# A change to a kernel

A Trainium2 kernel in Tile. Each change is traced through the code before it is run; then its result is given, and at the end why.

## The reference

~~~python
import jax, jax.numpy as jnp
from jax import lax
import numpy as np
D_MODEL = 1024
BATCH = 1
SEQ = 1024
DEPTH = 1
CHUNK = 64
EPS = 1e-6
GLA_HEADS = 4
GLA_DK = 128
GLA_DV = 128
GLA_LOWRANK = 16
GLA_TAU = 16.0
GLA_QK = GLA_HEADS * GLA_DK
GLA_V = GLA_HEADS * GLA_DV
SGU_GROUPS = 4
SGU_GROUP_DIM = 128
SGU_BLOCK = 128
SGU_W = SGU_GROUPS * SGU_GROUP_DIM
PEER_HEADS = 8
PEER_DKEY = 256
PEER_NKEYS = 128
PEER_TOPK = 16
PEER_EXPERTS = PEER_NKEYS * PEER_NKEYS
PEER_TOKEN_BLOCK = 128
IN_COLS = (GLA_QK, GLA_QK, GLA_V, GLA_V, GLA_LOWRANK, SGU_W, SGU_W, D_MODEL, D_MODEL)
IN_WIDTH = sum(IN_COLS)
kernel_name = "hybrid_gla_sgu_peer_block"
def rmsnorm(x, g):
    xf = x.astype(jnp.float32)
    y = xf * lax.rsqrt(jnp.mean(xf * xf, axis=-1, keepdims=True) + EPS)
    return (y * g.astype(jnp.float32)).astype(x.dtype)
def gla_branch(q, k, v, r, a_lr, w_a2, b_a, g_out):
    B, S, _ = q.shape
    NC = S // CHUNK
    f32 = jnp.float32
    qc = q.astype(f32).reshape(B, NC, CHUNK, GLA_HEADS, GLA_DK) * (GLA_DK ** -0.5)
    kc = k.astype(f32).reshape(B, NC, CHUNK, GLA_HEADS, GLA_DK)
    vc = v.astype(f32).reshape(B, NC, CHUNK, GLA_HEADS, GLA_DV)
    log_a = jax.nn.log_sigmoid((a_lr @ w_a2 + b_a).astype(f32)) / GLA_TAU
    log_a = log_a.reshape(B, NC, CHUNK, GLA_HEADS, GLA_DK)
    cum = jnp.cumsum(log_a, axis=2)
    total = cum[:, :, -1]
    k_dec = kc * jnp.exp(total[:, :, None] - cum)
    chunk_kv = jnp.einsum('bnchk,bnchv->bnhkv', k_dec, vc)
    decay = jnp.exp(total)
    def step(state, inp):
        dec, kv, qq = inp
        state = dec[..., None] * state + kv
        out = jnp.einsum('bchk,bhkv->bchv', qq, state)
        return state, out
    init = jnp.zeros((B, GLA_HEADS, GLA_DK, GLA_DV), f32)
    _, o = lax.scan(step, init, (jnp.moveaxis(decay, 1, 0), jnp.moveaxis(chunk_kv, 1, 0),
                                 jnp.moveaxis(qc, 1, 0)))
    o = jnp.moveaxis(o, 0, 1).reshape(B, S, GLA_HEADS, GLA_DV)
    o = o * lax.rsqrt(jnp.mean(o * o, axis=-1, keepdims=True) + EPS)
    o = o.reshape(B, S, GLA_V) * g_out.astype(f32)
    return (o * jax.nn.silu(r.astype(f32))).astype(q.dtype)
def sgu_branch(u, v, ln_g, ln_b, w_s, b_s):
    B, S, _ = v.shape
    f32 = jnp.float32
    vf = v.astype(f32)
    mu = jnp.mean(vf, axis=-1, keepdims=True)
    var = jnp.mean(jnp.square(vf - mu), axis=-1, keepdims=True)
    vn = (vf - mu) * lax.rsqrt(var + EPS) * ln_g.astype(f32) + ln_b.astype(f32)
    NB = S // SGU_BLOCK
    vn = vn.reshape(B, NB, SGU_BLOCK, SGU_GROUPS, SGU_GROUP_DIM)
    pos = jnp.arange(SGU_BLOCK) // CHUNK
    mask = pos[:, None] >= pos[None, :]
    w = jnp.where(mask[None], w_s.astype(f32), 0.0)
    mixed = jnp.einsum('gij,bnjgc->bnigc', w, vn) + b_s.astype(f32).T[None, None, :, :, None]
    return (u.astype(f32) * mixed.reshape(B, S, SGU_W)).astype(u.dtype)
def peer(x, w_q, sub_k1, sub_k2, expert_u, expert_v):
    B, S, D = x.shape
    T = B * S
    f32 = jnp.float32
    xt = x.reshape(T, D)
    q = (xt @ w_q).astype(f32).reshape(T, PEER_HEADS, 2, PEER_DKEY // 2)
    s1 = jnp.einsum('thd,kd->thk', q[:, :, 0], sub_k1.astype(f32))
    s2 = jnp.einsum('thd,kd->thk', q[:, :, 1], sub_k2.astype(f32))
    v1, i1 = lax.top_k(s1, PEER_TOPK)
    v2, i2 = lax.top_k(s2, PEER_TOPK)
    cand = (v1[..., :, None] + v2[..., None, :]).reshape(T, PEER_HEADS, PEER_TOPK * PEER_TOPK)
    vals, ci = lax.top_k(cand, PEER_TOPK)
    ia = ci // PEER_TOPK
    ib = ci % PEER_TOPK
    idx = jnp.take_along_axis(i1, ia, axis=-1) * PEER_NKEYS + jnp.take_along_axis(i2, ib, axis=-1)
    gates = jax.nn.softmax(vals, axis=-1)
    NBLK = T // PEER_TOKEN_BLOCK
    HK = PEER_HEADS * PEER_TOPK
    idx = idx.reshape(NBLK, PEER_TOKEN_BLOCK, HK)
    gates = gates.reshape(NBLK, PEER_TOKEN_BLOCK, HK)
    xb = xt.reshape(NBLK, PEER_TOKEN_BLOCK, D)
    def block(args):
        xx, ii, gg = args
        u = expert_u[ii]
        h = jnp.einsum('tkd,td->tk', u, xx).astype(f32)
        a = (jax.nn.gelu(h) * gg).astype(x.dtype)
        return jnp.einsum('tk,tkd->td', a, expert_v[ii])
    out = lax.map(block, (xb, idx, gates))
    return out.reshape(B, S, D)
def setup_inputs(seed: int = 0) -> dict:
    key = jax.random.key(seed)
    ks = jax.random.split(key, 24)
    f32 = jnp.float32
    L, D = DEPTH, D_MODEL
    nrm = lambda k, shape, scale: jax.random.normal(k, shape, f32) * scale
    return {
        "x": jax.random.normal(ks[0], (BATCH, SEQ, D), f32),
        "norm1_g": 1.0 + nrm(ks[1], (L, D), 0.02),
        "w_in": nrm(ks[2], (L, D, IN_WIDTH), D ** -0.5),
        "w_gate_up": nrm(ks[3], (L, GLA_LOWRANK, GLA_QK), GLA_LOWRANK ** -0.5),
        "b_gate": 1.0 + nrm(ks[4], (L, GLA_QK), 0.1),
        "gla_norm_g": 1.0 + nrm(ks[5], (L, GLA_V), 0.02),
        "sgu_ln_g": 1.0 + nrm(ks[6], (L, SGU_W), 0.02),
        "sgu_ln_b": nrm(ks[7], (L, SGU_W), 0.02),
        "sgu_w": nrm(ks[8], (L, SGU_GROUPS, SGU_BLOCK, SGU_BLOCK), 0.5 * SGU_BLOCK ** -0.5),
        "sgu_b": 1.0 + nrm(ks[9], (L, SGU_GROUPS, SGU_BLOCK), 0.02),
        "w_branch_a": nrm(ks[10], (L, GLA_V, D), GLA_V ** -0.5),
        "w_branch_b": nrm(ks[11], (L, SGU_W, D), SGU_W ** -0.5),
        "w_out": nrm(ks[12], (L, D, D), D ** -0.5),
        "norm2_g": 1.0 + nrm(ks[13], (L, D), 0.02),
        "peer_wq": nrm(ks[14], (L, D, PEER_HEADS * PEER_DKEY), D ** -0.5),
        "peer_k1": nrm(ks[15], (L, PEER_NKEYS, PEER_DKEY // 2), (PEER_DKEY // 2) ** -0.5),
        "peer_k2": nrm(ks[16], (L, PEER_NKEYS, PEER_DKEY // 2), (PEER_DKEY // 2) ** -0.5),
        "peer_u": nrm(ks[17], (L, PEER_EXPERTS, D), D ** -0.5),
        "peer_v": nrm(ks[18], (L, PEER_EXPERTS, D), PEER_HEADS ** -0.5),
        "final_g": 1.0 + nrm(ks[19], (D,), 0.02),
    }
def reference(x, norm1_g, w_in, w_gate_up, b_gate, gla_norm_g, sgu_ln_g, sgu_ln_b, sgu_w, sgu_b,
              w_branch_a, w_branch_b, w_out, norm2_g, peer_wq, peer_k1, peer_k2, peer_u, peer_v,
              final_g):
    offs = np.cumsum(IN_COLS)[:-1].tolist()
    h = x
    for l in range(DEPTH):
        n1 = rmsnorm(h, norm1_g[l])
        proj = n1 @ w_in[l]
        q, k, v, r, a_lr, su, sv, ga, gb = jnp.split(proj, offs, axis=-1)
        y_a = gla_branch(q, k, v, r, a_lr, w_gate_up[l], b_gate[l], gla_norm_g[l])
        su = jax.nn.gelu(su)
        sv = jax.nn.gelu(sv)
        y_b = sgu_branch(su, sv, sgu_ln_g[l], sgu_ln_b[l], sgu_w[l], sgu_b[l])
        merged = (jax.nn.sigmoid(ga) * (y_a @ w_branch_a[l])
                  + jax.nn.sigmoid(gb) * (y_b @ w_branch_b[l]))
        h = h + merged @ w_out[l]
        n2 = rmsnorm(h, norm2_g[l])
        h = h + peer(n2, peer_wq[l], peer_k1[l], peer_k2[l], peer_u[l], peer_v[l])
    return rmsnorm(h, final_g)
_drawn_inputs = setup_inputs
def setup_inputs(seed=0):
    import zlib
    import numpy as np
    out = dict(_drawn_inputs(seed))
    spreads = {}
    factors = {'gla_norm_g': 64.664,
     'sgu_ln_g': 140.776,
     'sgu_ln_b': 138.804,
     'sgu_b': 65.345,
     'final_g': 22.737,
     'norm2_g': 20.09}
    for name, (base, spread) in spreads.items():
        noise = np.random.default_rng([zlib.crc32(name.encode()), seed]).standard_normal(out[name].shape)
        drawn = base * np.exp(spread * noise) if base else spread * noise
        out[name] = __import__('jax').numpy.asarray(drawn.astype(out[name].dtype))
    for name, factor in factors.items():
        out[name] = (out[name] * factor).astype(out[name].dtype)
    return out
~~~

## The kernel

This version passes the check below.

~~~python
from contextlib import ExitStack
import concourse.bass as bass
import concourse.tile as tile
from concourse import mybir
from concourse.masks import make_identity
from concourse._compat import with_exitstack
F32 = mybir.dt.float32
F32R = mybir.dt.float32r
BF16 = mybir.dt.bfloat16
I32 = mybir.dt.int32
U32 = mybir.dt.uint32
AF = mybir.ActivationFunctionType
ALU = mybir.AluOpType
AX = mybir.AxisListType
PSUM = bass.MemoryType.PSUM
DRAM = bass.MemoryType.DRAM
P = 128
T = 1024
D = 1024
DC = D // P
NBLK = T // P
EPS = 1e-6
HEADS = 8
TOPK = 16
HK = HEADS * TOPK
NEG = -3.0e38
GROUPS = ((3, "d"), (2, "d"), (3, "g"))
GI = 3
GVB = 8
RATE_TOPK = 0.8
RATE_SCAT = 0.9
RATE_GATHER = 0.85
RECTS = ((0, 1, 16), (1, 1, 8), (2, 2, 5), (4, 4, 3), (8, 8, 1))
NCAND = sum(na * nb for _, na, nb in RECTS)
CH_SV, CH_K, CH_V, CH_R, CH_SU, CH_Q, CH_GA, CH_GB = 0, 4, 8, 12, 16, 20, 24, 32
@with_exitstack
def block_kernel(ctx: ExitStack, tc: tile.TileContext, a, out):
    nc = tc.nc
    kinds = [k for n, k in GROUPS for _ in range(n)]
    DB = [b for b in range(NBLK) if kinds[b] == "d"]
    GB = [b for b in range(NBLK) if kinds[b] == "g"]
    NB = len(DB)
    TB = NB * P
    const = ctx.enter_context(tc.tile_pool(name="const", bufs=1))
    keep = ctx.enter_context(tc.tile_pool(name="keep", bufs=1))
    tk = ctx.enter_context(tc.tile_pool(name="tk", bufs=1))
    dram = ctx.enter_context(tc.tile_pool(name="dram", bufs=1, space=DRAM))
    pmm = ctx.enter_context(tc.tile_pool(name="pmm", bufs=4, space=PSUM))
    psm = ctx.enter_context(tc.tile_pool(name="psm", bufs=2, space=PSUM))
    pgv = ctx.enter_context(tc.tile_pool(name="pgv", bufs=1, space=PSUM))
    fx0 = ctx.enter_context(ExitStack())
    fr = fx0.enter_context(tc.tile_pool(name="fr", bufs=1))
    ident = const.tile([P, P], F32, name="ident")
    make_identity(nc, ident)
    eps_t = const.tile([P, 1], F32, name="eps_t")
    nc.vector.memset(eps_t, EPS)
    iota_f = const.tile([P, P], F32, name="iota_f")
    nc.gpsimd.iota(iota_f, pattern=[[1, P]], base=0, channel_multiplier=0,
                   allow_small_or_imprecise_dtypes=True)
    h_d = [dram.tile([P, D], F32, name=f"h_d{b}") for b in range(NBLK)]
    n2_d = [dram.tile([P, D], F32, name=f"n2_d{b}") for b in range(NBLK)]
    s_d = [dram.tile([P, 2 * HEADS, P], F32, name=f"s_d{b}") for b in range(NBLK)]
    idx_f, gate = {}, {}
    for b in range(NBLK):
        idx_f[b] = (fr if b in DB else keep).tile([P, HK], F32, name=f"idx_f{b}")
        gate[b] = keep.tile([P, HK], F32, name=f"gate{b}")
    g_d = {b: dram.tile([P * P, P], F32, name=f"g_d{b}") for b in DB}
    col = const.tile([P, 1], F32, name="col")
    nc.gpsimd.iota(col, pattern=[[0, 1]], base=0, channel_multiplier=1, allow_small_or_imprecise_dtypes=True)
    zero = fr.tile([P, D], F32, name="zero")
    nc.vector.memset(zero, 0.0)
    state0 = fr.tile([P, 4, P], F32, name="state", tag="state", bufs=2)
    nc.vector.memset(state0, 0.0)
    S = {"state": state0}
    def mm_ps(name):
        t = pmm.tile([P, 512], F32, name=name, tag="mm")
        return t
    def sm_ps(name):
        t = psm.tile([P, 512], F32, name=name, tag="sm")
        return t
    def rstd_of(pool, ss, scale, n, name):
        v = pool.tile([P, n], F32, name=name + "v", tag=name + "v", bufs=2)
        nc.vector.tensor_scalar(v, ss, scale, EPS, op0=ALU.mult, op1=ALU.add)
        s = pool.tile([P, n], F32, name=name + "s", tag=name + "s", bufs=2)
        nc.scalar.activation(s, v, AF.Sqrt)
        r = pool.tile([P, n], F32, name=name + "r", tag=name + "r", bufs=2)
        nc.vector.reciprocal(r, s)
        q = pool.tile([P, n], F32, name=name + "q", tag=name + "q", bufs=2)
        nc.vector.tensor_tensor(q, r, r, op=ALU.mult)
        nc.vector.tensor_tensor(q, q, v, op=ALU.mult)
        nc.vector.tensor_scalar(q, q, -0.5, 1.5, op0=ALU.mult, op1=ALU.add)
        nc.vector.tensor_tensor(r, r, q, op=ALU.mult)
        return r
    def rms_rows(pool, x, g, o, name):
        ss = pool.tile([P, 1], F32, name=name + "ss", tag=name + "ss", bufs=2)
        nc.scalar.activation(o, x, AF.Square, accum_out=ss)
        r = rstd_of(pool, ss, 1.0 / D, 1, name)
        nc.vector.scalar_tensor_tensor(o, x, r, g, op0=ALU.mult, op1=ALU.mult)
    def transpose_split(src, hi, lo, nch):
        for c0 in range(0, nch, 4):
            ps = sm_ps("tp")
            for c in range(4):
                nc.tensor.transpose(ps[:, c * P:(c + 1) * P], src[:, (c0 + c) * P:(c0 + c + 1) * P], ident)
            pv = ps.rearrange("p (c t) -> p c t", c=4)
            nc.scalar.activation(hi[:, c0:c0 + 4, :], pv, AF.Copy)
            nc.vector.tensor_tensor(lo[:, c0:c0 + 4, :], pv, hi[:, c0:c0 + 4, :].bitcast(F32), op=ALU.subtract)
    def bcast_row(pool, src, n, name, tag=None):
        t = pool.tile([P, n], F32, name=name, tag=tag or name)
        nc.sync.dma_start(t, src.to_broadcast([P, n]))
        return t
    kT = const.tile([P, 2, P], F32, name="kT")
    nc.sync.dma_start(kT, a["kT"])
    wga = fr.tile([17, 512], F32, name="wga")
    nc.sync.dma_start(wga, a["w_ga"])
    mask = fr.tile([P, P], F32, name="mask")
    dif = fr.tile([P, P], F32, name="dif")
    nc.gpsimd.iota(dif, pattern=[[-1, P]], base=0, channel_multiplier=1,
                   allow_small_or_imprecise_dtypes=True)
    nc.vector.tensor_scalar(mask, dif, 0.0, None, op0=ALU.is_gt)
    nc.vector.memset(mask[64:128, 0:64], 0.0)
    ind = fr.tile([P, 2], F32, name="ind")
    nc.vector.memset(ind, 0.0)
    nc.vector.memset(ind[0:64, 0:1], 1.0)
    nc.vector.memset(ind[64:128, 1:2], 1.0)
    def front(g0, nb, pump):
        TG = nb * P
        with ExitStack() as fx:
            fp = fx.enter_context(tc.tile_pool(name=f"fp{g0}", bufs=1))
            wp = fx.enter_context(tc.tile_pool(name=f"wp{g0}", bufs=2))
            wk = fx.enter_context(tc.tile_pool(name=f"wk{g0}", bufs=2))
            def load_w(src, c0, n):
                hi = wp.tile([P, DC, n * P], F32R, name="whi", tag="whi")
                lo = wp.tile([P, DC, n * P], F32R, name="wlo", tag="wlo")
                for j in range(n):
                    raw = wp.tile([P, DC, P], F32, name="wraw", tag="wraw", bufs=2)
                    nc.sync.dma_start(raw, src[c0 + j])
                    sl = slice(j * P, (j + 1) * P)
                    nc.scalar.activation(hi[:, :, sl], raw, AF.Copy)
                    nc.vector.tensor_tensor(lo[:, :, sl], raw, hi[:, :, sl].bitcast(F32), op=ALU.subtract)
                return hi, lo
            def mm3(ps, lh, ll, rh, rl, n, first=True, last=True):
                for c in range(n):
                    nc.tensor.matmul(ps, lh(c), rh(c), start=first and c == 0, stop=False)
                    nc.tensor.matmul(ps, lh(c), rl(c), start=False, stop=False)
                    nc.tensor.matmul(ps, ll(c), rh(c), start=False, stop=last and c == n - 1)
            g1 = bcast_row(fp, a["g1"], D, "g1", tag="grow")
            nh = fp.tile([P, DC, TG], F32R, name="nh", tag="nh")
            nl = fp.tile([P, DC, TG], F32R, name="nl", tag="nl")
            for b in range(nb):
                xr = wk.tile([P, D], F32, name="xr", tag="row", bufs=3)
                nc.sync.dma_start(xr, a["x"][(g0 + b) * P:(g0 + b + 1) * P, :])
                n1 = wk.tile([P, D], F32, name="n1", tag="row", bufs=3)
                rms_rows(wk, xr, g1, n1, "r1")
                bl = slice(b * P, (b + 1) * P)
                transpose_split(n1, nh[:, :, bl], nl[:, :, bl], DC)
            def proj_nat(c0, evac):
                for half in range(2):
                    hi, lo = load_w(a["wt"], c0 + 2 * half, 2)
                    for b in range(nb):
                        bl = slice(b * P, (b + 1) * P)
                        ps = mm_ps("pn")
                        mm3(ps[:, :256], lambda c: nh[:, c, bl], lambda c: nl[:, c, bl],
                            lambda c: hi[:, c, :], lambda c: lo[:, c, :], DC)
                        evac(b, half, ps[:, :256])
            def proj_tr(src, c0, n, evac, mh=None, ml=None):
                mh, ml = (nh, nl) if mh is None else (mh, ml)
                for c2 in range(0, n, 2):
                    hi, lo = load_w(src, c0 + c2, 2)
                    for j in range(2):
                        sl = slice(j * P, (j + 1) * P)
                        ps = mm_ps("pt")
                        mm3(ps[:, :TG], lambda c: hi[:, c, sl], lambda c: lo[:, c, sl],
                            lambda c: mh[:, c, :], lambda c: ml[:, c, :], DC)
                        evac(c2 + j, ps[:, :TG])
            ybh = fp.tile([P, 4, TG], F32R, name="ybh", tag="ya")
            ybl = fp.tile([P, 4, TG], F32R, name="ybl", tag="yb")
            yah = fp.tile([P, 4, TG], F32R, name="yah", tag="yc")
            yal = fp.tile([P, 4, TG], F32R, name="yal", tag="yd")
            with tc.tile_pool(name=f"sg{g0}", bufs=1) as sg:
                bs = sg.tile([1, 512], F32, name="bs")
                nc.sync.dma_start(bs, a["sgu_b"])
                wsp = sg.tile([P, 4, P], F32, name="wsp")
                nc.sync.dma_start(wsp, a["sgu_wT"])
                nc.vector.memset(wsp[64:128, :, 0:64], 0.0)
                ones1 = sg.tile([1, P], F32, name="ones1")
                nc.vector.memset(ones1, 1.0)
                lng = bcast_row(sg, a["ln_g"], 512, "lng")
                lnb = bcast_row(sg, a["ln_b"], 512, "lnb")
                sv = [sg.tile([P, 512], F32, name=f"sv{b}") for b in range(nb)]
                proj_nat(CH_SV, lambda b, half, ps: nc.scalar.activation(
                    sv[b][:, half * 256:(half + 1) * 256], ps, AF.Gelu_apprx_tanh))
                su = sg.tile([P, 4, TG], F32, name="su")
                proj_tr(a["wt"], CH_SU, 4, lambda c, ps: nc.scalar.activation(
                    su[:, c, :], ps, AF.Gelu_apprx_tanh))
                for b in range(nb):
                    st = wk.tile([P, 6], F32, name="st", tag="st")
                    nc.vector.bn_stats(st, sv[b])
                    mv = wk.tile([P, 2], F32, name="mv", tag="mv")
                    nc.vector.bn_aggr(mv, st)
                    r = rstd_of(wk, mv[:, 1:2], 1.0, 1, "rv")
                    vn = wk.tile([P, 512], F32, name="vn", tag="w5", bufs=3)
                    nc.vector.tensor_scalar(vn, sv[b], mv[:, 0:1], r, op0=ALU.subtract, op1=ALU.mult)
                    nc.vector.tensor_tensor(vn, vn, lng, op=ALU.mult)
                    nc.vector.tensor_tensor(vn, vn, lnb, op=ALU.add)
                    ps = sm_ps("mix")
                    nc.tensor.matmul(ps, ones1, bs, start=True, stop=False)
                    for g in range(4):
                        nc.tensor.matmul(ps[:, g * P:(g + 1) * P], vn[:, g * P:(g + 1) * P], wsp[:, g, :],
                                         start=False, stop=g == 3)
                    bl = slice(b * P, (b + 1) * P)
                    yb = wk.tile([P, 4, P], F32, name="yb", tag="w5", bufs=3)
                    nc.vector.tensor_tensor(yb, ps.rearrange("p (g t) -> p g t", g=4), su[:, :, bl], op=ALU.mult)
                    nc.scalar.activation(ybh[:, :, bl], yb, AF.Copy)
                    nc.vector.tensor_tensor(ybl[:, :, bl], yb, ybh[:, :, bl].bitcast(F32), op=ALU.subtract)
                    pump(6)
            with tc.tile_pool(name=f"gl{g0}", bufs=1) as gl:
                gout = bcast_row(gl, a["gla_g"], 512, "gout")
                nc.vector.tensor_scalar(gout, gout, 0.5, None, op0=ALU.mult)
                alr = gl.tile([17, TG], F32, name="alr")
                nc.vector.memset(alr, 1.0)
                wal = gl.tile([P, DC, 16], F32, name="wal")
                nc.sync.dma_start(wal, a["walr"])
                wah = wp.tile([P, DC, P], F32R, name="wah", tag="whi")
                wall = wp.tile([P, DC, P], F32R, name="wall", tag="wlo")
                nc.scalar.activation(wah, nh[:, :, 0:P].bitcast(F32), AF.Copy, scale=0.0)
                nc.scalar.activation(wall, nh[:, :, 0:P].bitcast(F32), AF.Copy, scale=0.0)
                nc.scalar.activation(wah[:, :, 0:16], wal, AF.Copy)
                nc.vector.tensor_tensor(wall[:, :, 0:16], wal, wah[:, :, 0:16].bitcast(F32), op=ALU.subtract)
                ps = mm_ps("pa")
                mm3(ps[:, :TG], lambda c: wah[:, c, :], lambda c: wall[:, c, :],
                    lambda c: nh[:, c, :], lambda c: nl[:, c, :], DC)
                nc.scalar.activation(alr[0:16, :], ps[0:16, :TG], AF.Copy)
                qT = gl.tile([P, 4, TG], F32, name="qT")
                proj_tr(a["wt"], CH_Q, 4, lambda c, ps: nc.scalar.activation(
                    qT[:, c, :], ps, AF.Copy, scale=float(P) ** -0.5))
                kn = [gl.tile([P, 512], F32, name=f"kn{b}") for b in range(nb)]
                vv = [gl.tile([P, 512], F32, name=f"vv{b}") for b in range(nb)]
                rs = [gl.tile([P, 512], F32, name=f"rs{b}") for b in range(nb)]
                proj_nat(CH_K, lambda b, half, ps: nc.scalar.activation(
                    kn[b][:, half * 256:(half + 1) * 256], ps, AF.Copy))
                proj_nat(CH_V, lambda b, half, ps: nc.scalar.activation(
                    vv[b][:, half * 256:(half + 1) * 256], ps, AF.Copy))
                def r_evac(b, half, ps):
                    sl = slice(half * 256, (half + 1) * 256)
                    th = wk.tile([P, 256], F32, name="th", tag="th")
                    nc.scalar.activation(th, ps, AF.Tanh, scale=0.5)
                    nc.vector.scalar_tensor_tensor(rs[b][:, sl], th, 1.0, ps, op0=ALU.add, op1=ALU.mult)
                    nc.vector.tensor_tensor(rs[b][:, sl], rs[b][:, sl], gout[:, sl], op=ALU.mult)
                proj_nat(CH_R, r_evac)
                for b in range(nb):
                    bl = slice(b * P, (b + 1) * P)
                    zp = sm_ps("zp")
                    nc.tensor.matmul(zp, alr[:, bl], wga, start=True, stop=True)
                    la = wk.tile([P, 512], F32, name="la", tag="w5", bufs=3)
                    nc.scalar.activation(la, zp, AF.Abs)
                    nc.scalar.activation(la, la, AF.Exp, scale=-1.0)
                    nc.scalar.activation(la, la, AF.Ln, bias=1.0)
                    nc.vector.scalar_tensor_tensor(la, zp, 0.0, la, op0=ALU.min, op1=ALU.subtract)
                    sp = sm_ps("sp")
                    nc.tensor.matmul(sp, mask, la, start=True, stop=True)
                    kd = wk.tile([P, 512], F32, name="kd", tag="w5", bufs=3)
                    nc.scalar.activation(kd, sp, AF.Exp, scale=1.0 / 16.0)
                    nc.vector.tensor_tensor(kd, kd, kn[b], op=ALU.mult)
                    tp = sm_ps("tot")
                    for h in range(4):
                        nc.tensor.matmul(tp[:, h * 2:h * 2 + 2], la[:, h * P:(h + 1) * P], ind,
                                         start=True, stop=True)
                    dec = wk.tile([P, 8], F32, name="dec", tag="dec")
                    nc.scalar.activation(dec, tp[:, 0:8], AF.Exp, scale=1.0 / 16.0)
                    op = sm_ps("op")
                    for ch in range(2):
                        c64 = slice(ch * 64, ch * 64 + 64)
                        kv = sm_ps("kv")
                        for h in range(4):
                            nc.tensor.matmul(kv[:, h * P:(h + 1) * P], kd[c64, h * P:(h + 1) * P],
                                             vv[b][c64, h * P:(h + 1) * P], start=True, stop=True)
                        new = fr.tile([P, 4, P], F32, name="state", tag="state", bufs=2)
                        for h in range(4):
                            nc.vector.scalar_tensor_tensor(new[:, h, :], S["state"][:, h, :],
                                                           dec[:, h * 2 + ch:h * 2 + ch + 1],
                                                           kv[:, h * P:(h + 1) * P], op0=ALU.mult, op1=ALU.add)
                        S["state"] = new
                        for h in range(4):
                            nc.tensor.matmul(op[c64, h * P:(h + 1) * P],
                                             qT[:, h, b * P + ch * 64:b * P + ch * 64 + 64], new[:, h, :],
                                             start=True, stop=True)
                    ss = wk.tile([P, 4], F32, name="oss", tag="oss")
                    ya = wk.tile([P, 512], F32, name="ya", tag="w5", bufs=3)
                    for h in range(4):
                        nc.scalar.activation(ya[:, h * P:(h + 1) * P], op[:, h * P:(h + 1) * P], AF.Square,
                                             accum_out=ss[:, h:h + 1])
                    r = rstd_of(wk, ss, 1.0 / P, 4, "ro")
                    for h in range(4):
                        hs = slice(h * P, (h + 1) * P)
                        nc.vector.scalar_tensor_tensor(ya[:, hs], op[:, hs], r[:, h:h + 1], rs[b][:, hs],
                                                       op0=ALU.mult, op1=ALU.mult)
                    transpose_split(ya, yah[:, :, bl], yal[:, :, bl], 4)
                    pump(6)
            with tc.tile_pool(name=f"mg{g0}", bufs=1) as mg:
                mh = mg.tile([P, DC, TG], F32R, name="mh")
                ml = mg.tile([P, DC, TG], F32R, name="ml")
                for c2 in range(0, DC, 2):
                    tgs = {}
                    for br, base in ((0, CH_GA), (1, CH_GB)):
                        wh, wl = load_w(a["wt"], base + c2, 2)
                        for j in range(2):
                            sl = slice(j * P, (j + 1) * P)
                            pg = mm_ps("pg")
                            mm3(pg[:, :TG], lambda c: wh[:, c, sl], lambda c: wl[:, c, sl],
                                lambda c: nh[:, c, :], lambda c: nl[:, c, :], DC)
                            tg = wk.tile([P, TG], F32, name="tg", tag="tg", bufs=5)
                            nc.scalar.activation(tg, pg[:, :TG], AF.Tanh, scale=0.5)
                            tgs[br, j] = tg
                    wh, wl = load_w(a["wab"], c2, 2)
                    for j in range(2):
                        sl = slice(j * P, (j + 1) * P)
                        for br, yh, yl in ((0, yah, yal), (1, ybh, ybl)):
                            pb = mm_ps("pb")
                            mm3(pb[:, :TG], lambda c: wh[:, br * 4 + c, sl], lambda c: wl[:, br * 4 + c, sl],
                                lambda c: yh[:, c, :], lambda c: yl[:, c, :], 4)
                            tg = tgs[br, j]
                            nc.vector.scalar_tensor_tensor(tg, tg, 1.0, pb[:, :TG], op0=ALU.add, op1=ALU.mult)
                        u0, u1 = tgs[0, j], tgs[1, j]
                        nc.vector.tensor_tensor(u0, u0, u1, op=ALU.add)
                        nc.scalar.activation(mh[:, c2 + j, :], u0, AF.Copy)
                        nc.vector.tensor_tensor(ml[:, c2 + j, :], u0, mh[:, c2 + j, :].bitcast(F32),
                                                op=ALU.subtract)
                    pump(6)
                ht = [fp.tile([P, D], F32, name=f"ht{b}", tag="y" + "abc"[b]) for b in range(nb)]
                for b in range(nb):
                    nc.sync.dma_start(ht[b], a["x"][(g0 + b) * P:(g0 + b + 1) * P, :])
                for q4 in range(4):
                    hi, lo = load_w(a["wo"], 2 * q4, 2)
                    sl = slice(q4 * 256, (q4 + 1) * 256)
                    for b in range(nb):
                        bl = slice(b * P, (b + 1) * P)
                        ps = mm_ps("po")
                        mm3(ps[:, :256], lambda c: mh[:, c, bl], lambda c: ml[:, c, bl],
                            lambda c: hi[:, c, :], lambda c: lo[:, c, :], DC)
                        nc.vector.scalar_tensor_tensor(ht[b][:, sl], ps[:, :256], 0.5, ht[b][:, sl],
                                                       op0=ALU.mult, op1=ALU.add)
                g2 = bcast_row(fp, a["g2"], D, "g2", tag="grow")
                n2h = fp.tile([P, DC, TG], F32R, name="n2h", tag="nh")
                n2l = fp.tile([P, DC, TG], F32R, name="n2l", tag="nl")
                for b in range(nb):
                    bl = slice(b * P, (b + 1) * P)
                    nc.sync.dma_start(h_d[g0 + b], ht[b])
                    n2 = wk.tile([P, D], F32, name="n2", tag="row", bufs=3)
                    rms_rows(wk, ht[b], g2, n2, "r2")
                    nc.sync.dma_start(n2_d[g0 + b], n2)
                    transpose_split(n2, n2h[:, :, bl], n2l[:, :, bl], DC)
            def q_evac(c, ps):
                h, half = divmod(c, 2)
                qp = wk.tile([P, TG], F32, name="qp", tag="tg", bufs=5)
                nc.scalar.activation(qp, ps, AF.Copy)
                sps = sm_ps("sps")
                for b in range(nb):
                    nc.tensor.matmul(sps[:, b * P:(b + 1) * P], qp[:, b * P:(b + 1) * P], kT[:, half, :],
                                     start=True, stop=True)
                sc = wk.tile([P, nb, P], F32, name="sc", tag="tg", bufs=5)
                nc.scalar.activation(sc, sps[:, :TG].rearrange("p (b k) -> p b k", b=nb), AF.Copy)
                for b in range(nb):
                    nc.sync.dma_start(s_d[g0 + b][:, c, :], sc[:, b, :])
                pump(3)
            proj_tr(a["wq"], 0, 2 * HEADS, q_evac, n2h, n2l)
    def top16(v, ix, s):
        n = s.shape[-1]
        nc.vector.max(v[:, 0:8], s)
        nc.vector.max_index(ix[:, 0:8], v[:, 0:8], s)
        s2 = tk.tile([P, P], F32, name="s2")
        nc.vector.match_replace(out=s2[:, :n], in_to_replace=v[:, 0:8], in_values=s, imm_value=NEG)
        nc.vector.max(v[:, 8:16], s2[:, :n])
        nc.vector.max_index(ix[:, 8:16], v[:, 8:16], s2[:, :n])
    def topk_steps(b):
        vals = tk.tile([P, HK], F32, name="vals")
        for h in range(HEADS):
            s = tk.tile([P, 2, P], F32, name="s")
            nc.sync.dma_start(s, s_d[b][:, 2 * h:2 * h + 2, :])
            v = tk.tile([P, 2, TOPK], F32, name="v")
            ix = tk.tile([P, 2, TOPK], U32, name="ix")
            for half in range(2):
                top16(v[:, half, :], ix[:, half, :], s[:, half, :])
            x = tk.tile([P, 2, TOPK], F32, name="xf")
            nc.vector.tensor_scalar(x[:, 0, :], ix[:, 0, :], 128.0, None, op0=ALU.mult)
            nc.vector.tensor_copy(x[:, 1, :], ix[:, 1, :])
            cd = tk.tile([P, NCAND], F32, name="cd")
            ci = tk.tile([P, NCAND], F32, name="ci")
            o = 0
            for a0, na, nbb in RECTS:
                for dst, p in ((cd, v), (ci, x)):
                    sh = [P, na, nbb]
                    nc.vector.tensor_tensor(
                        dst[:, o:o + na * nbb].rearrange("p (i j) -> p i j", i=na),
                        p[:, 0, a0:a0 + na].unsqueeze(2).to_broadcast(sh),
                        p[:, 1, 0:nbb].unsqueeze(1).to_broadcast(sh), op=ALU.add)
                o += na * nbb
            yield 2.5
            pos = tk.tile([P, TOPK], U32, name="pos")
            top16(vals[:, h * TOPK:(h + 1) * TOPK], pos, cd)
            pf = tk.tile([P, TOPK], F32, name="pf")
            nc.vector.tensor_copy(pf, pos)
            for k in range(TOPK):
                junk = tk.tile([P, NCAND], F32, name="junk")
                nc.vector.scalar_tensor_tensor(
                    junk, iota_f[:, :NCAND], pf[:, k:k + 1], ci, op0=ALU.is_equal,
                    op1=ALU.mult, accum_out=idx_f[b][:, h * TOPK + k:h * TOPK + k + 1])
            yield 2.5
        g = gate[b].rearrange("p (h k) -> p h k", h=HEADS)
        vb = vals.rearrange("p (h k) -> p h k", h=HEADS)
        nc.vector.tensor_tensor(g, vb, vb[:, :, 0:1].to_broadcast([P, HEADS, TOPK]), op=ALU.subtract)
        nc.scalar.activation(gate[b], gate[b], AF.Exp)
        sm = tk.tile([P, HEADS], F32, name="sm")
        nc.vector.tensor_reduce(sm, g, axis=AX.X, op=ALU.add)
        rc = tk.tile([P, HEADS], F32, name="rc")
        nc.vector.reciprocal(rc, sm)
        nc.vector.tensor_tensor(g, g, rc.unsqueeze(2).to_broadcast([P, HEADS, TOPK]), op=ALU.mult)
        yield 1.0
    def zero_fill():
        for b in DB:
            gv = g_d[b].rearrange("(p r) t -> p (r t)", p=P)
            for q in range(4):
                n = P * P // 4
                nc.sync.dma_start(gv[:, q * n:(q + 1) * n].rearrange("p (r e) -> p r e", e=D),
                                  zero.unsqueeze(1).to_broadcast([P, n // D, D]))
    def scatter_steps(b):
        sx = keep.tile([P, HK], I32, name="sx", tag="sx", bufs=NB)
        nc.vector.tensor_scalar(sx, idx_f[b], float(P), col, op0=ALU.mult, op1=ALU.add)
        for k in range(HK):
            nc.gpsimd.indirect_dma_start(out=g_d[b].rearrange("e (t o) -> (e t) o", o=1),
                                         out_offset=bass.IndirectOffsetOnAxis(ap=sx[:, k:k + 1], axis=0),
                                         in_=gate[b][:, k:k + 1], in_offset=None, compute_op=ALU.add)
            yield 1.05
    def finish(pool, b, acc, fg):
        o = pool.tile([P, D], F32, name="fo", tag="fo", bufs=2)
        rms_rows(pool, acc, fg, o, "rf")
        nc.sync.dma_start(out[b * P:(b + 1) * P, :], o)
    def gather_steps(gat):
        ws = {}
        wz = [gat.tile([P, 4, 64], F32, name=f"wz{r}") for r in range(2)]
        for r in range(2):
            nc.vector.memset(wz[r], 0.0)
        def u_steps(b):
            ii = gat.tile([P, HK], I32, name="ii", bufs=2)
            nc.vector.tensor_copy(ii, idx_f[b])
            n2 = gat.tile([P, D], F32, name="gn2")
            nc.sync.dma_start(n2, n2_d[b])
            hv = gat.tile([P, HK], F32, name="hv")
            for k in range(HK):
                u = gat.tile([P, D], F32, name="gu", bufs=3)
                nc.gpsimd.indirect_dma_start(out=u, out_offset=None, in_=a["pu"],
                                             in_offset=bass.IndirectOffsetOnAxis(ap=ii[:, k:k + 1], axis=0))
                nc.vector.scalar_tensor_tensor(u, u, 1.0, n2, op0=ALU.mult, op1=ALU.mult,
                                               accum_out=hv[:, k:k + 1])
                yield 1.46
            w = gat.tile([P, HK], F32, name="w")
            nc.scalar.activation(w, hv, AF.Gelu_apprx_tanh)
            nc.vector.tensor_tensor(w, w, gate[b], op=ALU.mult)
            tp = sm_ps("wtp")
            nc.tensor.transpose(tp[:, 0:P], idx_f[b], ident)
            nc.tensor.transpose(tp[:, P:2 * P], w, ident)
            iT = gat.tile([P, P], I32, name="iT", bufs=2)
            nc.scalar.activation(iT, tp[:, 0:P], AF.Copy)
            wT = gat.tile([P, 32, 4], F32, name="wT", bufs=2)
            nc.scalar.activation(wT.rearrange("p t g -> p g t"), tp[:, P:2 * P].rearrange("p (g t) -> p g t", g=4),
                                 AF.Copy)
            ws[b] = (iT, wT)
            yield 0
        def v_steps(b):
            iT, wT = ws[b]
            acc = pgv.tile([P, 2, 512], F32, name="gacc")
            def products(r, vs):
                z = wz[r % 2]
                nc.scalar.activation(z[:, :, 31:32], wT[:, r, :].unsqueeze(2), AF.Copy)
                for dh in range(2):
                    for g in range(4):
                        nc.tensor.matmul(acc[32 * g:32 * g + 32, dh, :], z[:, g, 31 - r:63 - r],
                                         vs[g][:, dh * 512:(dh + 1) * 512], start=r == 0, stop=r == 31,
                                         tile_position=(0, 32 * g))
            prev = None
            for r in range(32):
                vs = []
                for g in range(4):
                    v = gat.tile([P, D], F32, name="gv", bufs=GVB)
                    t = 32 * g + r
                    nc.gpsimd.indirect_dma_start(out=v, out_offset=None, in_=a["pv"],
                                                 in_offset=bass.IndirectOffsetOnAxis(ap=iT[:, t:t + 1], axis=0))
                    vs.append(v)
                    yield 1.46
                if prev is not None:
                    products(r - 1, prev)
                prev = vs
            products(31, prev)
            yield 0
            res = gat.tile([P, D], F32, name="gres", tag="gu", bufs=3)
            nc.sync.dma_start(res, h_d[b])
            nc.vector.tensor_tensor(res, res, acc.rearrange("p a d -> p (a d)"), op=ALU.add)
            nc.sync.dma_start(h_d[b], res)
            yield 0
        def tu_steps(b):
            yield from topk_steps(b)
            yield from u_steps(b)
        yield from tu_steps(GB[0])
        for b in GB:
            its = [v_steps(b)] + ([tu_steps(b + 1)] if b + 1 in GB else [])
            while its:
                for it in list(its):
                    try:
                        yield next(it)
                    except StopIteration:
                        its.remove(it)
    queues = []
    class Queue:
        def __init__(self, rate, turns=False):
            self.its, self.rate, self.credit, self.turns = [], rate, 0.0, turns
            queues.append(self)
        def run(self, us):
            self.credit = min(self.credit, 0.0) + us * self.rate if not self.its else self.credit + us * self.rate
            while self.its and self.credit > 0:
                c = next(self.its[0], None)
                if c is None:
                    self.its.pop(0)
                else:
                    self.credit -= c
                    if self.turns:
                        self.its.append(self.its.pop(0))
    def pump(us):
        for q in queues:
            q.run(us)
    def drain():
        while any(q.its for q in queues):
            pump(10.0)
    def dense(pump):
        TP = TB // 2 if TB > 512 else TB
        NP = TB // TP
        with tc.tile_pool(name="dn", bufs=1) as dn:
            nh = dn.tile([P, DC, TB], F32R, name="dnh")
            nl = dn.tile([P, DC, TB], F32R, name="dnl")
            acc = [dn.tile([P, D], F32, name=f"dacc{b}") for b in range(NB)]
            for bb in range(NB):
                n2 = dn.tile([P, D], F32, name="dn2", tag="raw", bufs=3)
                nc.sync.dma_start(n2, n2_d[DB[bb]])
                bl = slice(bb * P, (bb + 1) * P)
                transpose_split(n2, nh[:, :, bl], nl[:, :, bl], DC)
                nc.sync.dma_start(acc[bb], h_d[DB[bb]])
            def split(dst, src):
                raw = dn.tile([P, D], F32, name="raw", tag="raw", bufs=3)
                nc.sync.dma_start(raw, src)
                hi = dn.tile([P, D], F32R, name=dst + "h", tag=dst + "h", bufs=2 if dst == "u" else GI)
                lo = dn.tile([P, D], F32R, name=dst + "l", tag=dst + "l", bufs=2 if dst == "u" else GI)
                nc.scalar.activation(hi, raw, AF.Copy)
                nc.vector.tensor_tensor(lo, raw, hi.bitcast(F32), op=ALU.subtract)
                return hi, lo
            def h_phase(i, G):
                uh, ul = split("u", a["ut"][i])
                A = dn.tile([P, TB], F32, name="A", bufs=1)
                ah = dn.tile([P, TB], F32R, name="ah", bufs=GI + 1)
                al = dn.tile([P, TB], F32R, name="al", bufs=GI + 1)
                for p in range(NP):
                    ts_ = slice(p * TP, (p + 1) * TP)
                    ps = mm_ps("hp")
                    for c in range(DC):
                        cs = slice(c * P, (c + 1) * P)
                        nc.tensor.matmul(ps[:, :TP], uh[:, cs], nh[:, c, ts_], start=c == 0, stop=False)
                        nc.tensor.matmul(ps[:, :TP], uh[:, cs], nl[:, c, ts_], start=False, stop=False)
                        nc.tensor.matmul(ps[:, :TP], ul[:, cs], nh[:, c, ts_], start=False, stop=c == DC - 1)
                    nc.scalar.activation(A[:, ts_], ps[:, :TP], AF.Gelu_apprx_tanh)
                Av = A.rearrange("p (s t) -> p s t", t=P)
                nc.vector.tensor_tensor(Av, Av, G, op=ALU.mult)
                nc.scalar.activation(ah, A, AF.Copy)
                nc.vector.tensor_tensor(al, A, ah.bitcast(F32), op=ALU.subtract)
                pump(6.5)
                return ah, al
            def v_phase(group):
                for b in range(NB):
                    bl = slice(b * P, (b + 1) * P)
                    for dh in range(2):
                        ds_ = slice(dh * 512, (dh + 1) * 512)
                        ps = mm_ps("vp")
                        n = len(group)
                        for x, (ah, al, vh, vl) in enumerate(group):
                            nc.tensor.matmul(ps, ah[:, bl], vh[:, ds_], start=x == 0, stop=False)
                            nc.tensor.matmul(ps, ah[:, bl], vl[:, ds_], start=False, stop=False)
                            nc.tensor.matmul(ps, al[:, bl], vh[:, ds_], start=False, stop=x == n - 1)
                        nc.vector.tensor_tensor(acc[b][:, ds_], acc[b][:, ds_], ps, op=ALU.add)
            prev, cur = None, []
            for i in range(P):
                G = dn.tile([P, NB, P], F32, name="G", bufs=2)
                for s in range(NB):
                    nc.sync.dma_start(G[:, s], g_d[DB[s]][i * P:(i + 1) * P, :])
                ah, al = h_phase(i, G)
                if not cur and prev is not None:
                    v_phase(prev)
                vh, vl = split("v", a["pv"][i * P:(i + 1) * P, :])
                cur.append((ah, al, vh, vl))
                if len(cur) == GI or i == P - 1:
                    prev, cur = cur, []
                pump(6.5)
            v_phase(prev)
            for b in range(NB):
                nc.sync.dma_start(h_d[DB[b]], acc[b])
    def topk_then_scatter(bs):
        for b in bs:
            yield from topk_steps(b)
            q_scat.its.append(scatter_steps(b))
    q_topk, q_scat, q_gat = Queue(RATE_TOPK), Queue(RATE_SCAT, turns=True), Queue(RATE_GATHER)
    g0 = 0
    for nb, kind in GROUPS:
        front(g0, nb, pump)
        if g0 == 0:
            zero_fill()
        if kind == "d":
            q_topk.its.append(topk_then_scatter(range(g0, g0 + nb)))
        g0 += nb
    drain()
    fx0.close()
    with tc.tile_pool(name="gat", bufs=1) as gat:
        q_gat.its.append(gather_steps(gat))
        dense(pump)
        drain()
    with tc.tile_pool(name="fin", bufs=2) as fin:
        fg = bcast_row(fin, a["gf"], D, "fg")
        for b in DB + GB:
            x = fin.tile([P, D], F32, name="fx")
            nc.sync.dma_start(x, h_d[b])
            finish(fin, b, x, fg)
def layouts(i):
    import numpy as np
    def c(x):
        return np.ascontiguousarray(x)
    def chunks(w):
        n = w.shape[1] // P
        return c(w.reshape(DC, P, n, P).transpose(2, 1, 0, 3))
    r = {k: np.asarray(v) for k, v in i.items()}
    w = r["w_in"][0]
    q, k, v, rr, al, su, sv, ga, gb = np.split(w, np.cumsum([512, 512, 512, 512, 16, 512, 512, 1024])[:8], axis=1)
    wt = chunks(np.concatenate([sv, k, v, rr, su, q, ga, gb], axis=1))
    wab = np.concatenate([r["w_branch_a"][0], r["w_branch_b"][0]], axis=0)
    u = r["peer_u"][0]
    return {
        "x": c(r["x"][0]),
        "wt": wt,
        "walr": c(al.reshape(DC, P, 16).transpose(1, 0, 2)),
        "w_ga": c(np.concatenate([r["w_gate_up"][0], r["b_gate"]], axis=0)),
        "wab": chunks(wab),
        "wo": chunks(r["w_out"][0]),
        "wq": chunks(r["peer_wq"][0]),
        "kT": c(np.stack([r["peer_k1"][0].T, r["peer_k2"][0].T], axis=1)),
        "g1": c(r["norm1_g"]),
        "g2": c(r["norm2_g"]),
        "gf": c(r["final_g"][None]),
        "ln_g": c(r["sgu_ln_g"]),
        "ln_b": c(r["sgu_ln_b"]),
        "gla_g": c(r["gla_norm_g"]),
        "sgu_b": c(r["sgu_b"][0].reshape(1, 512)),
        "sgu_wT": c(r["sgu_w"][0].transpose(2, 0, 1)),
        "ut": c(u.reshape(P, P, DC, P).transpose(0, 3, 2, 1)),
        "pu": c(u),
        "pv": c(r["peer_v"][0]),
    }
def kernel(**inputs):
    import concourse.bacc as bacc
    from concourse.bass_utils import run_bass_kernel_spmd
    nc = bacc.Bacc("TRN2", target_bir_lowering=False, num_devices=1)
    arrays, args = {}, {}
    for name, x in layouts(inputs).items():
        arrays["in_" + name] = x
        args[name] = nc.dram_tensor("in_" + name, x.shape, mybir.dt.from_np(x.dtype), kind="ExternalInput").ap()
    y = nc.dram_tensor("out_y", (T, D), F32, kind="ExternalOutput").ap()
    with tile.TileContext(nc) as tc:
        block_kernel(tc, args, y)
    r = run_bass_kernel_spmd(nc, [arrays], core_ids=[0])
    return r.results[0]["out_y"].reshape(1, T, D)
~~~

## The check

Each version is built for the chip and then run in the instruction-level simulator with its race detector on. The run must end, and the outputs must be finite and agree with the reference within bounds. A version can fail by a data race, a semaphore race, a deadlock, NaN or inf, wrong values, a read of memory that it has not written, or a refusal by the build. The simulator fills memory that was never written with NaN and refuses most reads of bytes that still belong to an earlier tile. Tile gives a tile its slot at its first write; tiles of one tag take their slots in the order in which the code first writes them, while other ready work may be reordered; a deadlock over slots is found when the kernel is built.

## Change 1, to the kernel above

~~~diff
--- before.py
+++ after.py
@@ -24,11 +24,12 @@
 TOPK = 16
 HK = HEADS * TOPK
 NEG = -3.0e38
-GROUPS = ((3, "d"), (2, "d"), (3, "g"))
+GROUPS = ("ddd", "ddg", "gg")
+HEAD = 24
 GI = 3
-GVB = 8
+GVB = 7
 RATE_TOPK = 0.8
-RATE_SCAT = 0.9
+RATE_SCAT = 2.0
 RATE_GATHER = 0.85
 RECTS = ((0, 1, 16), (1, 1, 8), (2, 2, 5), (4, 4, 3), (8, 8, 1))
 NCAND = sum(na * nb for _, na, nb in RECTS)
@@ -36,7 +37,7 @@
 @with_exitstack
 def block_kernel(ctx: ExitStack, tc: tile.TileContext, a, out):
     nc = tc.nc
-    kinds = [k for n, k in GROUPS for _ in range(n)]
+    kinds = "".join(GROUPS)
     DB = [b for b in range(NBLK) if kinds[b] == "d"]
     GB = [b for b in range(NBLK) if kinds[b] == "g"]
     NB = len(DB)
@@ -529,7 +530,7 @@
     def drain():
         while any(q.its for q in queues):
             pump(10.0)
-    def dense(pump):
+    def dense(pump, q_scat):
         TP = TB // 2 if TB > 512 else TB
         NP = TB // TP
         with tc.tile_pool(name="dn", bufs=1) as dn:
@@ -550,11 +551,10 @@
                 nc.scalar.activation(hi, raw, AF.Copy)
                 nc.vector.tensor_tensor(lo, raw, hi.bitcast(F32), op=ALU.subtract)
                 return hi, lo
-            def h_phase(i, G):
+            a_d = [dram.tile([P, TB], F32, name=f"a_d{i}") for i in range(HEAD)]
+            def h_phase(i):
                 uh, ul = split("u", a["ut"][i])
-                A = dn.tile([P, TB], F32, name="A", bufs=1)
-                ah = dn.tile([P, TB], F32R, name="ah", bufs=GI + 1)
-                al = dn.tile([P, TB], F32R, name="al", bufs=GI + 1)
+                A = dn.tile([P, TB], F32, name="A", bufs=2)
                 for p in range(NP):
                     ts_ = slice(p * TP, (p + 1) * TP)
                     ps = mm_ps("hp")
@@ -564,11 +564,17 @@
                         nc.tensor.matmul(ps[:, :TP], uh[:, cs], nl[:, c, ts_], start=False, stop=False)
                         nc.tensor.matmul(ps[:, :TP], ul[:, cs], nh[:, c, ts_], start=False, stop=c == DC - 1)
                     nc.scalar.activation(A[:, ts_], ps[:, :TP], AF.Gelu_apprx_tanh)
-                Av = A.rearrange("p (s t) -> p s t", t=P)
-                nc.vector.tensor_tensor(Av, Av, G, op=ALU.mult)
+                pump(6.5)
+                return A
+            def gated(i, A):
+                G = dn.tile([P, NB, P], F32, name="G", bufs=2)
+                for s in range(NB):
+                    nc.sync.dma_start(G[:, s], g_d[DB[s]][i * P:(i + 1) * P, :])
+                ah = dn.tile([P, TB], F32R, name="ah", bufs=GI + 1)
+                al = dn.tile([P, TB], F32R, name="al", bufs=GI + 1)
+                nc.vector.tensor_tensor(A, A, G.rearrange("p s t -> p (s t)"), op=ALU.mult)
                 nc.scalar.activation(ah, A, AF.Copy)
                 nc.vector.tensor_tensor(al, A, ah.bitcast(F32), op=ALU.subtract)
-                pump(6.5)
                 return ah, al
             def v_phase(group):
                 for b in range(NB):
@@ -582,12 +588,18 @@
                             nc.tensor.matmul(ps, ah[:, bl], vl[:, ds_], start=False, stop=False)
                             nc.tensor.matmul(ps, al[:, bl], vh[:, ds_], start=False, stop=x == n - 1)
                         nc.vector.tensor_tensor(acc[b][:, ds_], acc[b][:, ds_], ps, op=ALU.add)
+            for i in range(HEAD):
+                nc.sync.dma_start(a_d[i], h_phase(i))
+            while q_scat.its:
+                q_scat.run(10.0)
             prev, cur = None, []
             for i in range(P):
-                G = dn.tile([P, NB, P], F32, name="G", bufs=2)
-                for s in range(NB):
-                    nc.sync.dma_start(G[:, s], g_d[DB[s]][i * P:(i + 1) * P, :])
-                ah, al = h_phase(i, G)
+                if i < HEAD:
+                    A = dn.tile([P, TB], F32, name="A", bufs=2)
+                    nc.sync.dma_start(A, a_d[i])
+                else:
+                    A = h_phase(i)
+                ah, al = gated(i, A)
                 if not cur and prev is not None:
                     v_phase(prev)
                 vh, vl = split("v", a["pv"][i * P:(i + 1) * P, :])
@@ -604,18 +616,19 @@
             q_scat.its.append(scatter_steps(b))
     q_topk, q_scat, q_gat = Queue(RATE_TOPK), Queue(RATE_SCAT, turns=True), Queue(RATE_GATHER)
     g0 = 0
-    for nb, kind in GROUPS:
+    for ks in GROUPS:
+        nb = len(ks)
         front(g0, nb, pump)
         if g0 == 0:
             zero_fill()
-        if kind == "d":
-            q_topk.its.append(topk_then_scatter(range(g0, g0 + nb)))
+        q_topk.its.append(topk_then_scatter([b for b in range(g0, g0 + nb) if b in DB]))
         g0 += nb
-    drain()
+    while q_topk.its:
+        pump(10.0)
     fx0.close()
     with tc.tile_pool(name="gat", bufs=1) as gat:
         q_gat.its.append(gather_steps(gat))
-        dense(pump)
+        dense(pump, q_scat)
         drain()
     with tc.tile_pool(name="fin", bufs=2) as fin:
         fg = bcast_row(fin, a["gf"], D, "fg")
~~~

### Trace

1. The diff, hunk by hunk.
 - Constants: `GROUPS` becomes `("ddd", "ddg", "gg")`, with `HEAD = 24`, `GVB` 8→7 and `RATE_SCAT` 0.9→2.0.
 - `kinds = "".join(GROUPS)`.
 - `dense` takes `q_scat`.
 - 24 new DRAM tiles `a_d{i}`. `h_phase` loses `G`, `ah`, `al`, and tag `A` goes to 2 bufs.
 - `gated` takes over the `G` loads, the gate multiply and the split.
 - `dense` runs 24 `h_phase` calls first, storing `A` to `a_d`; it then runs `q_scat` until empty, and the main loop reloads `A` for i < 24.
 - The driver queues top-k only for blocks in `DB`, and waits for `q_topk` alone before `fx0.close()`.

2. Block sets. `kinds` is "dddddggg", so DB = 0..4, GB = 5..7, NB = 5, TB = 640, the same sets as before. The fronts run with (g0, nb) = (0,3), (3,3), (6,2). For nb = 3, TG = 384, within a 512-column bank; for nb = 2, TG = 256. `"y" + "abc"[b]` covers b ≤ 2. Pool names `fp0`, `fp3`, `fp6` stay distinct. The widest front is still nb = 3, which the g0 = 0 front already had next to `fr`, `keep` and `tk`. Closed.

3. Top-k order. `topk_steps(b)` reads `s_d[b]`, and its queue entry is appended after the front that writes `s_d[b]`. The second list is [3, 4] and the third is empty. Block 5 gets its top-k through `tu_steps(GB[0])`, later than `front(3)`. An empty list makes a generator whose `next` gives None, so it is popped. `idx_f` for GB lives in `keep`. Closed.

4. Does a scatter read `idx_f` after `fr` has closed? `idx_f[b]` for DB is in `fr`, and `scatter_steps` is lazy: its `sx` multiply-add is traced only at its first `next`. `drain()` used to finish every scatter before `fx0.close()`; now only `q_topk` must be empty.
 - The last scatter (b = 4) is appended inside `q_topk.run`. `pump` visits `q_topk` before `q_scat`, since `queues` follows construction order.
 - The third, empty generator is appended after `front(6)`, so `q_topk.its` is non-empty and at least one `pump(10.0)` runs. In the pump that empties the list, `q_scat` runs afterwards with 20 credits added to a balance above −1.05: at least 18 steps at 1.05.
 - `turns=True` rotates after each step, and at most five generators exist, so every one is entered within five steps.
 All five `sx` writes are therefore traced before the close. `sx` sits in `keep` with 5 bufs for 5 blocks; later scatter steps read only `sx` and `gate` (both `keep`) and `g_d`. `zero`, also in `fr`, is read by `zero_fill`, traced after the first front. Its readers hold its bytes until their DMAs finish, as Tile tracks releases.

5. Does `G` read `g_d` before all scatters are traced? The first `gated` call comes after `while q_scat.its: q_scat.run(10.0)`. Each run adds 20 credits, and an exhausted generator is popped, so the loop ends with all 5 × 128 scatters traced. Nobody appends to `q_scat` afterwards, because `q_topk` is empty. The Trainium skill's DMA page warns that an accumulating DMA beside another access of the same bytes loses writes unless the earlier one's semaphore is waited for. Here `g_d[b]` is a Tile DRAM tile; `zero_fill`, scatters and `G` loads appear in that order on it, so Tile places the waits. Values are complete at the read.

6. `a_d` and `A`. For i = 0: `h_phase(0)` writes both halves of `A` (columns 0:320 and 320:640, TP = 320), and the DMA stores [128, 640]. i = 2 takes the slot of i = 0 after that store. Last head trip: i = 23. The main loop at i = 0 writes `A` by loading `a_d[0]`, fully written; the load of a Tile DRAM tile waits for its store. At i = 24, `h_phase(24)` computes `A` directly. i = 127 does the same, and the `i == P - 1` branch leaves a last group of two (126, 127) for the final `v_phase`. Every `a_d` index 0..23 is stored once and loaded once.

7. `gated` operands. `A` is F32 [128, 640]; `G` is [128, 5, 128] whole, so `"p s t -> p (s t)"` gives 640 contiguous columns, in the same s-major order as the columns of `nh`. Both operands and the in-place output are SBUF tiles at partition 0. `ah` and `al` keep 4 bufs: three of `prev` plus the first of the new group, before `v_phase(prev)` is traced. `vh`/`vl` with 3 come after it. The order matches before.

8. `GVB` = 7: can the gather block itself? At trip r the four `gv` gathers are traced before `products(r - 1, prev)`. For r = 1, tiles 0..3 (r = 0) and 4..6 fill seven slots; the eighth must take tile 0's slot, whose reader `products(0, ...)` comes later in the code. Does `products(0)` need the eighth gather? It reads `wz[0]`, `wT` and gathers 0..3, and writes `acc`; none depends on the eighth. Since other ready work may be reordered past the blocked first write, its matmuls are scheduled, tile 0 is released and the gather proceeds. Middle, r = 16: same pattern, `wz[1]` waiting only for `products(13)`. Across blocks, `products(0)` of b + 1 needs `acc`, freed by `res + acc` of b. That needs `products(31)` and one `gu` slot, whose earlier users are gathers and multiplies and, for b = 6, block 5's `res` tile; none of them touches `gv`. No cycle appears; the cost is lost overlap.

9. Space and PSUM. Tag `A` grows by 640 × 4 = 2560 bytes; `gv` shrinks by 1024 × 4 = 4096 bytes. Net −1536 bytes while `gat` and `dn` are live together. `pmm` 4 + `psm` 2 + `pgv` 2 = 8 banks, unchanged.

10. New concurrency: scatters and the gather queue both issue from GpSimd during the head phase. Scatters touch `g_d`; gathers read `a["pu"]` and `a["pv"]` and write `gat` tiles. `tk` tiles are used by `gather_steps` only after `q_topk` emptied. The memory is disjoint, and the final `drain()` still finishes `q_gat` before `gat` closes.

11. Weighing. The riskiest access is the read of `idx_f` in `fr` by the last `sx`; the rotating queue plus the closing `pump(10.0)` settles it. Next is the seven-slot `gv` ring, which relies on later ready matmuls going ahead. The arithmetic is unchanged, so a pass is forecast, with slot deadlock as the main remaining doubt.

Verdict before the run: it passes the check (chance of passing: 86 in 100).

### Result

The version passed the check.

## Why change 1 passed

A near version gave wrong values:

~~~text
output 0 (1, 1024, 1024): relative error 7.066e-02 (under 2e-2 is asked for); farthest at (0, 467, 327): 0.04648037999868393 for 37.369598388671875
~~~

From that version to this one:

~~~diff
--- before.py
+++ after.py
@@ -30,5 +30,5 @@
 GVB = 7
 RATE_TOPK = 0.8
-RATE_SCAT = 0.9
+RATE_SCAT = 2.0
 RATE_GATHER = 0.85
 RECTS = ((0, 1, 16), (1, 1, 8), (2, 2, 5), (4, 4, 3), (8, 8, 1))
@@ -531,5 +531,5 @@
         while any(q.its for q in queues):
             pump(10.0)
-    def dense(pump):
+    def dense(pump, q_scat):
         TP = TB // 2 if TB > 512 else TB
         NP = TB // TP
@@ -591,4 +591,6 @@
             for i in range(HEAD):
                 nc.sync.dma_start(a_d[i], h_phase(i))
+            while q_scat.its:
+                q_scat.run(10.0)
             prev, cur = None, []
             for i in range(P):
@@ -627,5 +629,5 @@
     with tc.tile_pool(name="gat", bufs=1) as gat:
         q_gat.its.append(gather_steps(gat))
-        dense(pump)
+        dense(pump, q_scat)
         drain()
     with tc.tile_pool(name="fin", bufs=2) as fin:
~~~

The new head phase computes 24 `A` tiles with scatters still queued, so the place most easily broken is the first `G` load from `g_d` in `gated`. The lines `while q_scat.its:` / `q_scat.run(10.0)` stand before `for i in range(P):`; once they end, all 5 × 128 accumulating scatters are traced, before any `G` read. Tile orders accesses by the order in which the code writes them (a rule of the language), so each load then waits for the scatters.

The near version lacks that loop and runs the queue at `RATE_SCAT = 0.9`. There `pump` calls alone spread the scatters, and a scatter traced after the `G` load that reads its expert's rows arrives too late: those gates are read as the zeros of `zero_fill`, and their expert terms drop out. The output stays finite with relative error 7.066e-02. The farthest point is row 467, in block 3, a `"d"` block whose top-k is queued only after the second front; late scatters there are likely. The message names no access pair. Of the differing lines, the loop is the one that guarantees the order. Counted from the `pump` calls, the rate of 2.0 already empties the queue within the 24 head steps (156 µs give 297 scatters, for fewer than 250 left), while at 0.9 about 320 of the 640 are still queued at the first `G` load.

On a chip. No chip run of this version is shown, and a pass in the simulator leaves that open.

The trace in hindsight. The forecast was right. Step 5 decided it: it found the loop that guarantees an empty `q_scat` before the first `gated`, a guarantee that the near version lacks. Step 11 ranks "the read of `idx_f` in `fr` by the last `sx`" as riskiest; the near run shows the `g_d` read of step 5 was the one that broke. Step 4's count holds: 20 credits over a balance above −1.05 give at least 18 steps, and at most five generators rotate. The result settles step 8's doubt about seven `gv` slots: the build found no slot deadlock. Step 8 rested on other ready work being reordered past a blocked first write, a stated rule.

To carry over. When work from a lazily run queue is deferred past a phase, check that every queued write to a buffer is traced before the first traced read of it; Tile orders only what the code has already written.
